# A change to a kernel

A Trainium2 kernel in raw Bass. Each change is traced through the code before it is run; then its result is given, and at the end why.

## The inputs

From the reference program:

~~~python
D_MODEL = 1024
BATCH = 1
SEQ = 512
DEPTH = 1
CONV_CH = D_MODEL
CONV_WIDTH = 31
N_HEADS = 16
HEAD_DIM = 64
ATTN_DIM = N_HEADS * HEAD_DIM
DILATION_GROUPS = ((128, 1), (512, 4), (2048, 16))
ATTN_BLOCK = 128
D_FF = 2816
FFN_CONV_WIDTH = 3
EPS = 1e-6
SPLITS = (2 * CONV_CH, 2 * CONV_CH + ATTN_DIM, 2 * CONV_CH + 2 * ATTN_DIM, 2 * CONV_CH + 3 * ATTN_DIM)
IN_COLS = 2 * CONV_CH + 3 * ATTN_DIM + 2 * D_MODEL
DEPTH_2 = 2
CHUNK = 64
Q_BLOCK = 128
N_MIXERS = 3
HEAD_DIM_2 = D_MODEL // N_HEADS
INNER = N_HEADS * HEAD_DIM_2
IDX_HEADS = 8
IDX_DIM = 64
TOPK_MAX = 256
DIFF_HEADS = N_HEADS // 2
DIFF_DIM = HEAD_DIM_2
ROPE_THETA = 10000.0
LN_EPS = 1e-5
RMS_EPS = 1e-5
ALPHA = (2.0 * DEPTH_2) ** 0.25
BETA = (8.0 * DEPTH_2) ** -0.25
A_IN = 4 * INNER + IDX_HEADS * IDX_DIM + IDX_HEADS + IDX_DIM
B_IN = 4 * INNER
C_IN = 4 * INNER
_drawn_inputs = setup_inputs
def setup_inputs(seed=0):
    out = dict(first_inputs(seed))
    for name, value in second_inputs(seed + 1).items():
        if name != "x":
            out[name + "_2"] = value
    return out
def setup_inputs(seed=0):
    import zlib
    import numpy as np
    out = dict(_drawn_inputs(seed))
    spreads = {}
    factors = {'gate_b': 8.0, 'conv_b': 3.847, 'q_norm_g': 3.914, 'k_norm_g': 3.407, 'ffn_conv_b': 3.867}
    for name, (base, spread) in spreads.items():
        noise = np.random.default_rng([zlib.crc32(name.encode()), seed]).standard_normal(out[name].shape)
        drawn = base * np.exp(spread * noise) if base else spread * noise
        out[name] = __import__('jax').numpy.asarray(drawn.astype(out[name].dtype))
    for name, factor in factors.items():
        out[name] = (out[name] * factor).astype(out[name].dtype)
    return out
~~~

## The kernel

This version passes the check below. Parts that the changes do not touch are left out, as marked.

~~~python
from contextlib import ExitStack
import math
import numpy as np
import concourse.bass as bass
from concourse import mybir
ALU = mybir.AluOpType
ACT = mybir.ActivationFunctionType
F32 = mybir.dt.float32
F32R = mybir.dt.float32r
I32 = mybir.dt.int32
P = 128
S = 512
D = 1024
KT = D // P
NT = S // P
HEADS = 16
PAIRS = HEADS // 2
# ... lines 18 to 24 left out
ALPHA = (2.0 * 2) ** 0.25
# ... lines 26 to 30 left out
EXTRA = 5
AFTER_SCORES = (3, 4, 7)
AFTER_WEIGHTS = (5, 6)
RAWS, LOWS = 2, 4
# ... lines 35 to 38 left out
FIRST_HALVED = {"out_a": 4, "out_b": 4}
# ... lines 40 to 47 left out
for _n, _w in (("norm1_g", KT), ("gate_b", 2 * KT), ("conv_w", KT * TAPS), ("conv_b", KT), ("conv_norm_g", KT),
               ("q_norm_g", 1), ("k_norm_g", 1), ("norm2_g", KT), ("ffn_w0", 2 * FT), ("ffn_w1", 2 * FT),
               ("ffn_w2", 2 * FT), ("ffn_b", 2 * FT), ("ln_g0", KT), ("ln_g1", KT), ("ln_b0", KT), ("ln_b1", KT),
# ... lines 51 to 69 left out
def stick_order():
    return head_order("qb", "kb", "gb", (1, 1, 0, 1, 1, 1, 2, 1))
# ... lines 72 to 80 left out
def chunk_plan():
    plan = []
    for c in range(KT):
        plan += [("aval", c), ("agate", c)]
    plan += [("v", c) for c in range(KT)]
    plan += gate_order()
    plan += [("attn_out", c) for c in range(KT)]
    plan += [("conv_out", c) for c in range(KT)]
    plan += [("out", c) for c in range(KT)]
    plan += ffn_order()
    plan += [("kiwi", 0)] + [("qi", c) for c in range(4)]
    plan += [("va", c) for c in range(KT)]
    plan += dsa_order()
    plan += [("out_a", c) for c in range(KT)]
    plan += [("vb", c4 + 4 * half) for c4 in range(4) for half in range(2)]
    plan += stick_order()
    plan += [("out_b", c) for c in range(KT)]
    return plan
def more_slots(key):
    if key[0] in ("attn_out", "out_a", "out_b") and key[1] == 3:
        return key[0], AFTER_SCORES[-1:]
    if key[0] in FIRST_HALVED and key[1] >= FIRST_HALVED[key[0]]:
        return key[0], AFTER_SCORES + AFTER_WEIGHTS
    return ("out_a", AFTER_SCORES + AFTER_WEIGHTS) if key[0] == "vb" else (None, ())
def slot_plan(plan):
    users = {s: -1 for s in range(3 + EXTRA)}
    slots, before = [], []
    for c, key in enumerate(plan):
        s = min((0, 1, 2) + more_slots(key)[1], key=lambda s: (users[s], s))
        slots.append(s)
        before.append(users[s] if users[s] >= 0 else None)
        users[s] = c
    return slots, before
def low_plan(slots):
    used = {s: -1 for s in range(LOWS + EXTRA)}
    lows, before = [], []
    for c, slot in enumerate(slots):
        s = LOWS + slot - 3 if slot >= 3 else min(range(LOWS), key=lambda s: used[s])
        lows.append(s)
        before.append(used[s] if used[s] >= 0 else None)
        used[s] = c
# ... lines 122 to 128 left out
def through(tokens):
    return max([at for _, _, at in tokens], default=0.0)
class Engine:
# ... lines 132 to 137 left out
    def wait(self, tokens):
        for sem, value, at in tokens:
            self.time = max(self.time, at)
            if self.reached.get(sem.name, 0) < value:
                self.reached[sem.name] = value
                self.queue.append(lambda e, s=sem, v=value: e.wait_ge(s, v))
    def run(self, fn, after=(), cost=0.1):
# ... lines 145 to 147 left out
        self.queue.append(lambda e: fn(e).then_inc(self.sem, 1))
        return (self.sem, self.count, self.time + LAG)
    def silent(self, fn, after=(), cost=0.0):
        self.wait(after)
        self.time += cost
        self.queue.append(fn)
# ... lines 154 to 160 left out
class Bank:
# ... lines 162 to 166 left out
    def release(self, tokens):
        self.free = tokens
        self.pending = False
class Block:
    def __init__(self, nc, ctx, io):
        self.nc = nc
        self.io = io
        base = nc.sbuf_base + 31 & ~31
        self.arena = ctx.enter_context(nc.sbuf_tensor("arena", [P, 212832 // 4], F32))
        K = 1024
        def at(name, kib, shape, dt=F32):
            return nc.alloc_sbuf_tensor_at(name, [P] + shape, dt, offset=base + int(kib * K))
        self.w_raw = [at(f"w_raw{i}", 4 * i, [CHUNK]) for i in range(RAWS)]
        self.w_hi = [at(f"w_hi{i}", 12 + 4 * i, [CHUNK], F32R) for i in range(3)]
        self.w_lo = [at(f"w_lo{i}", a, [CHUNK], F32R) for i, a in enumerate((8, 24, 28, 32))]
        for i, a in enumerate((140, 148, 156, 164, 36)):
            self.w_hi.append(at(f"w_hi{3 + i}", a, [CHUNK], F32R))
# ... lines 184 to 189 stand in the diff
        self.r1v = at("r1v", 92, [PAIRS, NT, P])
        self.gates = at("gates", 108, [2 * KT, S])
        self.late_gates = at("late_gates", 180, [LATE_GATES, S])
        self.hid_hi = [at("hid0_hi", 108, [KT, S], F32R), self.x_hi]
        self.hid_lo = [at("hid0_lo", 124, [KT, S], F32R), self.x_lo]
        self.o_hi = at("o_hi", 108, [KT, S], F32R)
        self.o_lo = at("o_lo", 124, [KT, S], F32R)
        self.qi_both = [[at(f"qi_both{c}{a}", 108 + 4 * c + 2 * a, [S], F32R) for a in range(2)] for c in range(4)]
# ... lines 198 to 219 left out
        self.both = at("both", 187.5, [P])
# ... lines 221 to 227 left out
        self.half = [at(f"half{s}", 184 + 2 * s, [S]) for s in range(2)]
# ... lines 229 to 233 left out
        self.shift = [at(f"shift{k}", 188 + k, [HALF]) for k in range(KT)]
# ... lines 235 to 253 left out
        self.act = Engine(sem("act_done"))
        self.dve = Engine(sem("dve_done"))
# ... lines 256 to 259 left out
        self.plan = chunk_plan()
        self.phase_done = {}
        self.slots, self.slot_before = slot_plan(self.plan)
# ... lines 263 to 268 left out
        self.chunk_done = {}
# ... lines 270 to 282 left out
    def load(self, slot, out, in_, after=(), by=None):
        by = by or self.sp
        if slot not in self.dma_sems:
            self.dma_sems[slot] = [self.sem("dma_" + slot), 0]
        entry = self.dma_sems[slot]
        entry[1] += 16
        by.silent(lambda e: e.dma_start(out, in_).then_inc(entry[0], 16), after, 0.1)
        self.dma_time = max(self.dma_time, by.time) + max(0.5, out.shape[0] * size(out) * 4 / 270e3)
        return (entry[0], entry[1], self.dma_time + 2.0)
    def mm(self, out, lhsT, rhs, start, stop, after=(), signal=False, resumed=False):
# ... lines 293 to 296 left out
    def turn(self, out, in_, ident, after=(), signal=False):
# ... lines 298 to 300 left out
    def a_op(self, out, in_, func, after=(), **kw):
        return self.act.run(lambda e: e.activation(out, in_, func, **kw), after, 0.07 + size(out) * 0.00086 + 0.09 * len(kw))
# ... lines 303 to 308 left out
    def v_copy(self, out, in_, after=()):
        return self.dve.run(lambda e: e.tensor_copy(out, in_), after, 0.07 + size(out) * 0.0008)
    def v_tt(self, out, a, b, op, after=()):
# ... lines 312 to 320 left out
    def v_stt(self, out, a, s, b, op0, op1, after=()):
        cost = 0.07 + size(out) * 0.00115
        if not (banked(a) or banked(b)):
            cost = self.meet(self.dve, after, cost)
        return self.dve.run(lambda e: e.scalar_tensor_tensor(out, a, s, b, op0, op1), after, cost)
    def v_fill(self, out, value, after=()):
        return self.dve.run(lambda e: e.memset(out, value), after, 0.07 + size(out) * 0.0006)
    def p_tt(self, out, a, b, op, after=()):
        cost = self.meet(self.pool, after, 0.06 + size(out) * 0.00233)
        return self.pool.run(lambda e: e.tensor_tensor(out, a, b, op), after, cost)
    def p_copy(self, out, in_, after=()):
        return self.p_ts(out, in_, 1.0, 0.0, ALU.mult, ALU.add, after)
    def copy(self, out, in_, after=()):
# ... lines 334 to 337 left out
    def p_ts(self, out, a, s1, s2, op0, op1, after=()):
        cost = self.meet(self.pool, after, 0.25 + size(out) * 0.0008)
        return self.pool.run(lambda e: e.tensor_scalar(out, a, s1, s2, op0, op1), after, cost)
    def tt(self, out, a, b, op, after=()):
# ... lines 342 to 344 left out
        return (self.v_tt if by_dve < by_pool else self.p_tt)(out, a, b, op, after)
# ... lines 346 to 376 left out
    def start(self, steps, time=None):
        self.resume(self.pe.time if time is None else time, steps)
    def resume(self, time, steps):
        self.now = time
        wait = next(steps, None)
        if wait is not None:
            self.n_due += 1
            due = time + wait if isinstance(wait, (int, float)) else max(time, through(wait))
            self.due.append((due, self.n_due, steps))
# ... lines 386 to 399 left out
    def know(self, table, key):
        while key not in table:
            yield 0.3
        return table[key]
# ... lines 404 to 425 left out
    def loads(self):
        while self.n_dma < len(self.plan):
# ... lines 428 to 430 left out
            w = chunk_width(self.plan[c])
            self.chunk_in[c] = self.load(f"w{c % RAWS}", self.w_raw[c % RAWS][:, 0:w], self.io["weights"][c, :, 0:w], after)
            self.n_dma += 1
        self.n_streams -= 1
    def slot_ready(self, c, before):
        after = [(yield from self.know(self.chunk_in, c))]
        if self.slots[c] >= 3:
            scores, weights = yield from self.know(self.phase_done, more_slots(self.plan[c])[0])
            after += yield from self.know(scores if self.slots[c] in AFTER_SCORES else weights, HEADS - 1)
        if before is not None:
            after.append((yield from self.know(self.chunk_done, before)))
        return after
    def highs(self):
        for c in range(2, len(self.plan)):
            after = yield from self.slot_ready(c, self.slot_before[c])
            yield after
            w = chunk_width(self.plan[c])
# ... lines 448 to 450 left out
    def lows_stream(self):
        for c in range(2, len(self.plan)):
            after = yield from self.slot_ready(c, self.low_before[c])
            yield after
            if c < FIRST_SUBTRACTED or self.plan[c][0] in SUBTRACTED or self.plan[c] in SEAMS:
# ... lines 456 to 461 left out
    def subtract(self, c, after):
        w = chunk_width(self.plan[c])
        raw, hi, lo = self.w_raw[c % RAWS], self.w_hi[self.slots[c]], self.w_lo[self.lows[c]]
        for n in range(2):
            part = slice(w // 2 * n, w // 2 * (n + 1))
            behind = c < FIRST_SUBTRACTED - 2 or self.pool.time > self.now + 1.0 and self.dve.time < self.now + 0.3
            tok = (self.v_tt if behind else self.p_tt)(lo[:, part], raw[:, part], hi[:, part].bitcast(F32), ALU.subtract, after)
# ... lines 469 to 473 left out
    def add(self, c, after):
        raw, lo = self.w_raw[c % RAWS][:, :], self.w_lo[self.lows[c]][:, :]
# ... lines 476 to 480 left out
        self.chunk_lo[c] = [self.add_by_dma(f"add{self.lows[c]}", lo, self.io["weights"][c], [minus])]
# ... lines 482 to 490 left out
    def take(self, key):
        c = self.n_used
        assert self.plan[c] == key, (c, self.plan[c], key)
        self.n_used += 1
        return c
    def finish_tile(self, key, c, b, tok, evict):
        self.chunk_done[c] = tok
# ... lines 498 to 500 left out
    def unit(self, c, b, k, hi, lo, ready, last, signal=False):
# ... lines 502 to 507 left out
    def tiles(self, keys, hi, lo, ready, evict, n_k=KT):
# ... lines 509 to 523 left out
    def two_tiles(self, keys, hi, lo, ready, evict, n_k=KT, known=None, late=(), may=None, used=None):
        cs, bs = [], []
        def begin(key):
            cs.append(self.take(key))
            bs.append(self.bank())
# ... lines 529 to 531 left out
        for k, n in order:
# ... lines 533 to 536 left out
            second = used is not None and n == len(keys) - 1
            tok = self.unit(cs[n], bs[n], k, hi, lo, ready, False, second)
            if second:
                used[k] = [tok]
# ... lines 541 to 555 left out
        for key, c, b in zip(list(keys) + list(late), cs, bs):
            tok = self.unit(c, b, n_k - 1, hi, lo, ready, True)
            self.finish_tile(key, c, b, tok, evict)
            if used is not None and c == cs[-1]:
                used[n_k - 1] = [tok]
            self.tick()
            yield
    def half_tiles(self, keys, hi, lo, ready, evict):
        cs = [self.take(key) for key in keys]
        for half in range(2):
            cols = slice(HALF * half, HALF * (half + 1))
            for key, c in zip(keys, cs):
# ... lines 568 to 582 left out
                if half == 1:
                    self.chunk_done[c] = tok
    def move_values(self, src, out, t, scale, after):
# ... lines 586 to 591 left out
        return self.a_op(out, src, ACT.Identity, after, scale=scale[:, t:t + 1])
    def values(self, name, ready, v_all, out_ready, scale, own=()):
        for half in range(2):
            moved, banks = [], []
            for c4 in range(4):
                c = self.take((name, 4 * half + c4))
                for j in range(2):
                    k = 2 * c4 + j
                    for t in range(NT):
                        if k == 0:
                            if own:
                                self.acquire(own[t])
                            banks.append(own[t] if own else self.bank())
# ... lines 605 to 608 left out
                        if end:
                            self.chunk_done[c] = tok
                        if k == KT - 1:
# ... lines 612 to 615 left out
                            b.release([done])
                            moved.append(done)
# ... lines 618 to 622 left out
    def value_unit(self, c, j, k, t, b, ready, signal):
        wh, wl = self.w_hi[self.slots[c]], self.w_lo[self.lows[c]]
        cols = slice(j * S, (j + 1) * S)
        toks = slice(t * P, (t + 1) * P)
        last = k == KT - 1
        x_hi, x_lo = self.x_hi[:, k, toks], self.x_lo[:, k, toks]
        self.mm(b.ap[:, :], x_hi, wh[:, cols], k == 0, False, ready + [self.got(self.chunk_hi, c)])
        self.mm(b.ap[:, :], x_lo, wh[:, cols], False, False)
        return self.mm(b.ap[:, :], x_hi, wl[:, cols], False, last, self.got(self.chunk_lo, c), signal=last or signal)
    def half_values(self, name, x_ready, v_all):
        cs, moved = {}, {half: [] for half in range(2)}
        orders = [[(k, half, t) for k in range(KT) for half in range(2) for t in (0, 1)],
                  [(k, half, t) for half in range(2) for k in range(KT) for t in (2, 3)]]
        for n, order in enumerate(orders):
            banks = {}
            for k, half, t in order:
# ... lines 639 to 647 left out
                if end:
                    self.chunk_done[c] = tok
                if k == KT - 1:
# ... lines 651 to 655 left out
                    b.release([done])
                    moved[half].append(done)
# ... lines 658 to 661 left out
    def column_sums(self, b, col, acc, start, last, after, tiles=range(NT)):
# ... lines 663 to 667 left out
    def rsqrt(self, m, gy, t, ready):
        g, y = gy[:, 0, :], gy[:, 1, :]
        tok = self.v_ts(y.bitcast(I32), m.bitcast(I32), -0.5, MAGIC, ALU.mult, ALU.add, [ready])
        tok = self.v_tt(g, m, y, ALU.mult, [tok])
        both = t.rearrange("p (o n) -> p o n", o=1).to_broadcast([P, 2, t.shape[-1]])
        for n in range(3):
            tok = self.v_stt(t, g, -0.5, y, ALU.mult, ALU.mult, [tok])
            if n < 2:
                tok = self.v_stt(gy, both, 1.5, gy, ALU.add, ALU.mult, [tok])
            else:
                tok = self.v_stt(y, t, 1.5, y, ALU.add, ALU.mult, [tok])
        return tok
    def rsqrt_by_tables(self, m, y, t, ready):
        tok = self.a_op(y, m, ACT.Ln, [ready])
        tok = self.a_op(y, y, ACT.Exp, [tok], scale=-0.5)
        tok = self.v_tt(t, y, y, ALU.mult, [tok])
        tok = self.v_stt(t, t, -0.5, m, ALU.mult, ALU.mult, [tok])
        return self.v_stt(y, t, 1.5, y, ALU.add, ALU.mult, [tok])
    def keep_busy(self, n):
        b = yield from self.bank_soon()
        for i in range(n):
            tok = self.mm(b.ap[:, :], self.tri[:, :], self.x_hi[:, 0, :], True, True, self.x_ready[(0, 1)], signal=i == n - 1)
        b.release([tok])
    def spread(self, b, y, after, tiles=range(NT)):
# ... lines 692 to 696 left out
    def rms(self, acc, ready, eps, gy):
        yield ready
        b = yield from self.bank_soon()
        tok = self.column_sums(b, 0, acc, True, True, ready)
        yield [tok]
        m, t = self.stat_m, self.stat_t
        tok = self.v_ts(m, b.ap[:, 0:NT], eps, None, ALU.add, after=[tok])
        b.release([tok])
        tok = self.rsqrt(m, gy, t, tok)
# ... lines 706 to 710 left out
    def parts(self, hi, lo, src, ready, after=(), scale=None):
        ready = list(ready) + list(after)
        yield ready
        if scale is None:
            t_hi = self.a_op(hi, src, ACT.Copy, ready)
            yield [t_hi]
            t_lo = (self.v_tt if self.act_full else self.tt)(lo, src, hi.bitcast(F32), ALU.subtract, ready + [t_hi])
        else:
            t_hi = self.a_op(hi, src, ACT.Identity, ready, scale=scale)
            yield [t_hi]
            t_lo = self.v_stt(lo, src, scale, hi.bitcast(F32), ALU.mult, ALU.subtract, ready + [t_hi])
        return [t_hi, t_lo]
    def stacked(self, tiles, src, ready, scale=1.0, low=None):
# ... lines 724 to 727 left out
        func = ACT.Copy if isinstance(scale, float) else ACT.Identity
# ... lines 729 to 732 left out
        for a in range(2):
# ... lines 734 to 736 left out
            reads.append(self.v_stt(lo, src[own[a], :], by[a], hi.bitcast(F32), ALU.mult, ALU.subtract, ready + [his[a]]))
# ... lines 738 to 746 left out
    def zero_rows(self, tiles, after):
        self.k_lo = tiles
        self.zeros_ready = []
        for pair in tiles:
            for a in range(2):
                out = pair[a][:, :].bitcast(F32)
                self.zeros_ready.append(self.pool.run(lambda e, out=out: e.memset(out, 0.0), after, 0.3))
    def constants(self):
# ... lines 755 to 766 left out
        self.row_min = [self.cols(NT) for _ in range(2)]
        self.row_sum = [self.cols(NT) for _ in range(2)]
        self.row_inv = [self.cols(NT) for _ in range(2)]
        self.top8 = [self.cols(8) for _ in range(NT)]
# ... lines 771 to 773 left out
        for j in range(4):
            self.pads_ready.append(self.v_fill(self.pad_lo[:, j, 0:PAD], 0.0))
            self.pads_ready.append(self.v_fill(self.pad_hi[:, j, 0:PAD], 0.0))
# ... lines 777 to 781 left out
    def load_x(self, j, after=()):
        return self.load(f"x{j}", self.r1[:, 2 * j:2 * j + 2, :], self.io["x"][:, 2 * j:2 * j + 2, :], after)
    def first_norm(self):
        x_in, early = {}, {}
        def load_half(c, half, by=None):
            cols = slice(half * S, (half + 1) * S)
            early[(c, half)] = self.load(f"early{c}{half}", self.w_raw[c][:, cols], self.io["weights"][c, :, cols], by=by)
        def load_tile(k):
            x_in[k] = self.load(f"x_tile{k}", self.r1[:, k, :], self.io["x"][:, k, :])
        load_tile(0)
        g_in = self.load("norm1_g", self.vec[:, 0:KT], self.io["vectors"][:, 0:KT])
# ... lines 793 to 801 left out
        self.vec_in = self.load("vec", self.vec[:, KT:], self.io["vectors"][:, KT:])
        self.n_dma = 2
        self.full_ready = None
        self.ident_in = self.load("ident", self.ident[:, :], self.io["matrices"][:, 0:P])
# ... lines 806 to 955 left out
        after = [tok] + (yield from self.know(self.wide_ready, "h"))
# ... lines 957 to 966 left out
    def head_columns(self, kind, pp):
# ... lines 968 to 970 left out
        for half in range(2):
            c = self.take((kind, pp, half))
            wh, wl = self.w_hi[self.slots[c]], self.w_lo[self.lows[c]]
            for n in range(2):
# ... lines 975 to 978 left out
                for i in range(4):
                    k = 4 * half + i
                    cols = slice(2 * P * i, 2 * P * (i + 1))
                    for j in range(2):
# ... lines 983 to 986 left out
                        x_hi, x_lo = self.x_hi[:, k, toks], self.x_lo[:, k, toks]
# ... lines 988 to 1008 left out
        t1 = self.a_op(rows, b.ap[:, :], ACT.Copy, [tok] + free)
# ... lines 1010 to 1024 left out
        tok = self.v_stt(m3, m3, 1.0 / 64, inv2, ALU.mult, ALU.mult, self.first_rows + [t3] + self.wide_ready["h"])
        tok = self.v_ts(mean, mean, 1e-6, None, ALU.add, after=[tok])
        tok = self.rsqrt(mean, self.pair_gy, w, tok)
        tok = self.v_tt(y3, y3, inv, ALU.mult, [tok])
# ... lines 1029 to 1066 left out
    def soft_min(self, h, i, b, off, tok):
# ... lines 1068 to 1070 left out
        bias, ready = self.bias(h, i)
        src = b.ap[:, off:off + n]
        low = self.row_min[s][:, i:i + 1]
        def fn(e):
            return e.tensor_tensor_reduce(pr, src, bias, 1.0, 3e38, ALU.add, ALU.min, low)
        return self.dve.run(fn, [tok] + ready + self.t_done.get(h - 2, []), 0.07 + n * 0.00106)
    def soft_exp(self, h, i, tok):
        s = h % 2
        pr = self.prob[s][:, self.OFF[i]:self.OFF[i] + P * (i + 1)]
        return self.a_op(pr, pr, ACT.Exp, [tok], scale=-1.0, bias=self.row_min[s][:, i:i + 1],
                         accum_out=self.row_sum[s][:, i:i + 1])
    def scores_a(self, h):
# ... lines 1083 to 1088 left out
        b0.release([t3])
# ... lines 1090 to 1095 left out
        b1.release([t0])
# ... lines 1097 to 1102 left out
    def scores_b(self, h):
# ... lines 1104 to 1108 left out
        t1 = self.soft_min(h, 1, b0, 0, k1)
        b0.release([t1])
# ... lines 1111 to 1133 left out
    def turn_parts(self, h, b, a, n, tok, js):
        hi, lo = self.pt_hi[:, a:a + n], self.pt_lo[:, a:a + n]
        after = [tok] + self.pv_done.get(h - 1, [])
# ... lines 1137 to 1141 left out
        t2 = self.v_tt(lo, b.ap[:, 0:n], hi.bitcast(F32), ALU.subtract, after + [t])
        b.release([t2])
# ... lines 1144 to 1163 left out
    def split_v(self, p, v_all):
        after = (yield from self.know(self.v_ready, p)) + self.pv_done.get(2 * p - 1, [])
        yield after
        his, toks = [], []
        for a in range(2):
# ... lines 1169 to 1171 left out
            his.append((hi, lo, src, self.a_op(hi, src, ACT.Copy, after)))
        for hi, lo, src, t in his:
            yield [t]
            toks += [t, (self.v_tt if self.act_full else self.tt)(lo, src, hi.bitcast(F32), ALU.subtract, after + [t])]
        self.v_split[p] = toks
    def weigh(self, h, hi, lo, ready, b):
        p, a = h // 2, h % 2
        self.acquire(b)
        self.pe.wait(self.got(self.v_split, p))
# ... lines 1181 to 1190 left out
        def steps():
# ... lines 1192 to 1199 left out
            t2 = self.v_tt(out[own, :], b.ap[own, :], half[own, :], ALU.add, [t] + after)
            self.half_free[a] = [t2]
            b.release([t2])
            self.o_ready.setdefault(p, []).append(t2)
# ... lines 1204 to 1206 left out
    def fill(self, n):
        for _ in range(n):
# ... lines 1209 to 1213 left out
        if tokens is None or any(b.pending for b in banks):
            return math.inf
        return max([through(tokens)] + [through(b.free) for b in banks])
    def weave(self, streams, total=None, reserve=0, slack=0, ahead=None):
# ... lines 1218 to 1221 left out
        while waiting:
# ... lines 1223 to 1226 left out
            times = [self.ripe(*ask()) for ask, _ in waiting]
            n = times.index(min(times))
# ... lines 1229 to 1245 left out
    def reset_heads(self, name):
# ... lines 1247 to 1249 left out
        self.bias_used, self.p_ready, self.v_split, self.o_ready, self.half_free = {}, {}, {}, {}, {}
        self.exps, self.pt_ready, self.os_ready = {}, {}, {}
    def heads(self, v_all, *amounts):
        b0, b1 = self.sbank
        t0, t1 = self.tbank
        def weights(h):
            if all((h, j) in self.pt_ready for j in range(NT)) and h // 2 in self.v_split:
                return [t for j in range(NT) for t in self.pt_ready[(h, j)]] + self.v_split[h // 2]
# ... lines 1258 to 1278 left out
    def may_score(self, h):
        bias = [self.bias(h, i)[1] for i in range(NT)]
        if h // 2 in self.qk_ready and None not in bias and (h < 2 or h - 2 in self.t_done):
            return [t for ts in bias for t in ts] + self.qk_ready[h // 2]
    def fetch_alibi(self, h):
        if h < HEADS and h not in self.alibi_in:
            s = h % 2
            self.alibi_in[h] = self.load(f"alibi{s}", self.alibi[s][:, :], self.io["alibi"][h], self.bias_used.get(h - 2, []))
    def first_mixers(self):
# ... lines 1288 to 1302 left out
        for _ in self.two_tiles(glu[0:2], self.h, self.hl, ready, self.glu_evict):
            pass
        for _ in self.tiles(glu[2:], self.h, self.hl, ready, self.glu_evict):
            pass
        self.ring = self.psum
        for _ in self.values("v", ready, self.r1v, lambda: self.h_ready[KT - 1] + self.wide_ready["h"], self.h_inv):
# ... lines 1309 to 1318 left out
        def work():
# ... lines 1320 to 1324 left out
            yield from self.two_tiles(gate_order()[-2:], self.h, self.hl, ready, self.gate_evict, used=self.h_used)
# ... lines 1326 to 1332 left out
        self.bias = lambda h, i: (self.alibi[h % 2][:, 384 - P * i:S], [self.alibi_in[h]] if h in self.alibi_in else None)
        self.before_scores = lambda h: self.fetch_alibi(h + 1)
        self.o_out = lambda p: (self.r1[:, p, :], self.v_split[p])
# ... lines 1336 to 1338 left out
    def first_o(self, p):
        h_used = yield from self.know(self.h_used, p)
        self.os_ready[p] = yield from self.parts(self.x_hi[:, p, :], self.x_lo[:, p, :], self.r1[:, p, :], self.o_ready[p],
                                                 h_used)
    def attn_evict(self, key, b, tok):
        g = KT + key[1]
        after = [tok, (yield from self.know(self.gate_ready, g))]
        yield after
        gt = self.gate(g)
        t = self.v_stt(gt, gt, 1.0, b.ap[:, :], ALU.add, ALU.mult, after)
        b.release([t])
        self.y_b[key[1]] = t
    def first_out(self):
        x_in = [self.load_x(j, self.got(self.os_ready, 2 * j) + self.got(self.os_ready, 2 * j + 1)) for j in range(4)]
        a_ready = {}
        def conv_norm():
            for c in range(KT):
                yield from self.pad_known(c)
            bank, bt, _ = yield from self.rms(self.ext[2][:, :], [self.conv_sq], 1e-6, self.stat_gy)
            yield [bt]
            for k in range(KT):
                t = self.v_stt(self.r0[:, k, :], self.r0[:, k, :], self.v("conv_norm_g", k), bank.ap[:, :], ALU.mult, ALU.mult,
                               [bt, self.conv_done[k]])
                if k == KT - 1:
                    bank.release([t])
                self.start(conv_silu(k, t), self.now)
                yield 1.45
        def conv_silu(k, t):
# ... lines 1367 to 1372 left out
            t = self.v_stt(r, th, 1.0, r, ALU.add, ALU.mult, [t, t2])
# ... lines 1374 to 1378 left out
        for _ in self.tiles([("attn_out", c) for c in range(3, KT)], self.h, self.hl, lambda k: o_ready[k], self.attn_evict):
            pass
        o_used = self.chunk_done[self.n_used - 1]
        m_ready = {}
        def conv_evict(key, b, tok):
            c = key[1]
            ga, gb = self.gate(c), self.gate(KT + c)
            t = self.v_stt(ga, ga, 1.0, b.ap[:, :], ALU.add, ALU.mult, [tok, self.gate_ready[c]])
            b.release([t])
            t = self.v_stt(gb, gb, 2.0, ga, ALU.mult, ALU.add, [t, (yield from self.know(self.y_b, c))])
            m_ready[c] = yield from self.parts(self.x_hi[:, c, :], self.x_lo[:, c, :], gb, [t], [o_used])
        for _ in self.tiles([("conv_out", c) for c in range(KT)], lambda k: self.a_hi[:, k, :], lambda k: self.a_lo[:, k, :],
                            lambda k: self.got(a_ready, k), conv_evict):
            pass
        a_used = [self.chunk_done[self.n_used - 1]]
        self.sum_ready, self.h2_ready, self.sq_tok = {}, {}, {}
        def out_evict(key, b, tok):
            c = key[1]
            x = self.r1[:, c, :]
            t = self.v_stt(x, b.ap[:, :], 0.25, x, ALU.mult, ALU.add, [tok, x_in[c // 2]])
            b.release([t])
# ... lines 1400 to 1403 left out
        def square(c, x, t):
# ... lines 1405 to 1407 left out
            else:
# ... lines 1409 to 1411 left out
                self.sq_tok[c] = self.v_tt(acc, acc, sq, ALU.add, [t2, before])
        keys = [("out", c) for c in range(KT)]
        ready = lambda k: self.got(m_ready, k)
        for _ in self.two_tiles(keys[0:2], self.h, self.hl, ready, out_evict):
            pass
        for _ in self.tiles(keys[2:], self.h, self.hl, ready, out_evict):
            pass
    def feed_forward(self):
        wide = self.ext[0][:, :]
        def norm():
            tok = yield from self.know(self.sq_tok, KT - 1)
            b, t, _ = yield from self.rms(self.ext[2][:, :], [tok], 1e-6, self.stat_gy)
            yield [t]
            t = self.a_op(wide, b.ap[:, :], ACT.Copy, [t])
            b.release([t])
# ... lines 1427 to 1430 left out
        def up_evict(key, b, tok):
# ... lines 1432 to 1440 left out
            t = self.v_tt(z, b.ap[:, :], wide, ALU.mult, after)
            b.release([t])
            yield [t]
            t = self.a_op(u, z, ACT.Identity, [t] + after, scale=self.v("ffn_w2", n), bias=self.v("ffn_b", n))
            yield [t]
            t = self.v_stt(u[:, 2:S], z[:, 0:S - 2], self.v("ffn_w0", n), u[:, 2:S], ALU.mult, ALU.add, [t])
            t = self.v_stt(u[:, 1:S], z[:, 0:S - 1], self.v("ffn_w1", n), u[:, 1:S], ALU.mult, ALU.add, [t])
# ... lines 1448 to 1453 left out
            t2 = self.v_stt(z, z, 1.0, u, ALU.add, ALU.mult, [t2])
            prod, val = z, (yield from self.know(val_ready, i))
            yield [t2, val]
            t2 = self.v_tt(prod, z, self.r0[:, s + 1, :], ALU.mult, [t2, val])
            g = [a <= i < e for a, e in GROUPS].index(True)
# ... lines 1459 to 1463 left out
        def down_evict(key, b, tok):
            g, c = key[1], key[2]
            x = self.r1[:, c, :]
            t = self.v_stt(x, b.ap[:, :], 0.5, x, ALU.mult, ALU.add, [tok, self.sum_ready[c]])
            b.release([t])
            self.sum_ready[c] = t
            if g == len(GROUPS) - 1:
                self.x_ready[c] = yield from self.parts(self.x_hi[:, c, :], self.x_lo[:, c, :], x, [t], down_used[1])
# ... lines 1472 to 1476 left out
        for g, (a, e) in enumerate(GROUPS):
            lo_at = 0 if g == 0 else order.index(("down", g - 1, KT - 1)) + 1
            keys = order[lo_at:order.index(("down", g, 0))]
            if g == 0:
                for _ in self.two_tiles(keys[0:2], *up_args):
                    pass
                keys = keys[2:]
            for _ in self.tiles(keys, *up_args):
# ... lines 1485 to 1488 left out
            if g == len(GROUPS) - 1:
                for _ in self.two_tiles(keys[0:2], *args):
                    pass
                keys = keys[2:]
            for _ in self.tiles(keys, *args):
                pass
            down_used[g] = [self.chunk_done[self.n_used - 1]]
    def rope(self, j, b, tok, scale, rows):
# ... lines 1497 to 1504 left out
        t1 = self.v_stt(out[r, :], b.ap[r, :], scale, self.cos[r, :], ALU.mult, ALU.mult, [tok, moved, self.cos_in] + free)
        b.release([t1])
        yield [moved, self.sin_in]
        t2 = self.p_tt(sh[r, :], sh[r, :], self.sin[r, :], ALU.mult, [moved, self.sin_in])
        yield [t1, t2]
        return self.v_tt(out[r, :], out[r, :], sh[r, :], ALU.add, [t1, t2])
    def index_evict(self, key, b, tok):
        kind, c = key
        if kind == "qi":
# ... lines 1514 to 1517 left out
            toks, _ = yield from self.stacked(self.qi_both[c], self.rope_set[j][1], [t] + self.hid_used)
# ... lines 1519 to 1527 left out
        t1 = self.a_op(self.ki_both[0:64, :], src, ACT.Copy, [t] + self.hid_used)
        t2 = self.a_op(self.ki_both[64:128, :], src, ACT.Copy, [t] + self.hid_used)
        yield [t1]
        hi = self.ki_both[0:64, :].bitcast(F32)
        t3 = self.v_tt(self.ki_lo[0:64, :], src, hi, ALU.subtract, [t, t1] + self.hid_used)
        t4 = self.v_tt(self.ki_lo[64:128, :], src, hi, ALU.subtract, [t, t1])
        self.rope_free[0] = [t2, t4]
        self.qi_ready["ki"] = [t1, t2, t3, t4]
    def index_weights(self, wcol, tw):
# ... lines 1537 to 1545 left out
        wb.release([self.wi_ready])
# ... lines 1547 to 1554 left out
        t1 = self.v_fill(self.select[:, 0:P], 0.0)
        self.select_ready[0] = [self.v_fill(self.select[0:64, 64:P], BIG, [t1])]
        self.blank[0] = t0
    def index_scores(self):
        t0 = self.got(self.blank, 0)
        tok = {i: t0 for i in range(1, NT)}
        rel_free = {}
        def add(n, i, hd, b, t):
# ... lines 1563 to 1566 left out
            b.release([t])
# ... lines 1568 to 1570 left out
            tok[i] = self.v_stt(acc, rel, self.wi[:, c:c + 1], acc, ALU.mult, ALU.add, [t, tok[i], self.wi_ready])
# ... lines 1572 to 1593 left out
    def choose(self):
        tok = dict(self.score_done)
        for _ in range(K_TOP // 8):
# ... lines 1597 to 1612 left out
    def silu_gate(self, p, b, tok):
        g = self.r1[:, p, :]
        after = [tok] + self.x_ready[p]
# ... lines 1616 to 1618 left out
        t = self.v_stt(g, g, 1.0, b.ap[:, :], ALU.add, ALU.mult, [t, tok])
        b.release([t])
        self.gate_ready[p] = t
    def gated(self, p):
        o = self.r0[:, p, :]
        after = self.o_ready[p] + [(yield from self.know(self.gate_ready, p))]
        yield after
        t = (self.v_tt if self.act_full else self.tt)(o, o, self.r1[:, p, :], ALU.mult, after)
        after = [t for j in (0, 1) for t in self.rope_free.get(j, [])] if p >= 6 else []
        toks = yield from self.parts(self.o_hi[:, p, :], self.o_lo[:, p, :], o, [t], after)
        self.os_ready[p] = toks
    def sparse_mixer(self):
        self.hid_used = [self.chunk_done[self.n_used - 1]]
# ... lines 1632 to 1636 left out
        self.cos_in = self.load("cos", self.cos[:, :], self.io["rope"][0], self.hid_used)
        self.sin_in = self.load("sin", self.sin[:, :], self.io["rope"][1], self.hid_used)
# ... lines 1639 to 1644 left out
        for _ in self.two_tiles(keys[0:2], self.h, self.hl, ready, self.index_evict):
            pass
        for _ in self.tiles(keys[2:], self.h, self.hl, ready, self.index_evict):
            pass
        self.half_o = [self.ext[0], self.ext[0]]
        self.o_out = lambda p: (self.r0[:, p, :], self.v_split[p])
        self.finish = self.gated
        done = {}
        def evict(key, b, tok):
# ... lines 1654 to 1660 left out
            toks, _ = yield from self.stacked_pair(p, j, self.rope_set[j][1], [t])
# ... lines 1662 to 1671 left out
        self.dense = work()
        self.n_filled = 0
        self.in_heads = True
        self.pt_free = lambda: self.know(self.rope_free, 3)
        self.index_scores()
        self.beside = self.choose()
        self.bias = lambda h, i: (self.select[:, self.OFF[i]:self.OFF[i] + P * (i + 1)], self.select_ready.get(i))
        self.before_scores = lambda h: None
        self.heads(self.r0v, 32 * KT + 24, 8, 6)
# ... lines 1681 to 1686 stand in the diff
        n = HALF * len(halves)
# ... lines 1688 to 1697 stand in the diff
        if c == KT - 1:
            before = yield from self.know(u_sq, (c - 1, halves[0]))
            t1, t2 = t, self.a_op(sq, u, ACT.Square, [t, before])
        elif c == 0:
            after = [t] + self.half_free[0] + self.half_free[1] + list(self.gate_ready.values())
            t1 = self.a_op(su, u, ACT.Copy, after)
            t2 = self.a_op(acc, u, ACT.Square, after)
        else:
            before = yield from self.know(u_sq, (c - 1, halves[0]))
            t2 = self.a_op(sq, u, ACT.Square, [t, before])
            t1 = self.tt(su, su, u, ALU.add, [t, u_sum[(c - 1, halves[0])]])
            yield [t2]
            t2 = self.v_tt(acc, acc, sq, ALU.add, [t2, before])
        for half in halves:
            u_sum[(c, half)], u_sq[(c, half)] = t1, t2
    def project_and_norm(self, name, begun, *norm):
        self.shift_used = {}
        if not self.last_norm:
            self.x_ready = {}
# ... lines 1717 to 1722 stand in the diff
        for _ in self.tiles([(name, c) for c in range(begun, first)], hi, lo, lambda k: os_ready[k], self.mix_evict):
            pass
        self.half_tiles([(name, c) for c in range(first, KT)], hi, lo, lambda k: os_ready[k], self.mix_evict)
    def half_norm(self, half, u_ready, u_sum, u_sq, g, bias, finish, paces):
        most, end = (KT - 2, half), (KT - 1, half)
        t_u = yield from self.know(u_sum, most)
        t_q = yield from self.know(u_sq, most)
        yield [t_u, t_q]
        tiles = range(2 * half, 2 * half + 2)
        cols = slice(HALF * half, HALF * (half + 1))
# ... lines 1733 to 1742 left out
        if half and self.last_norm:
            yield from self.keep_busy(8)
        yield [t]
        t1 = self.v_copy(mu, b.ap[:, 2 * half:2 * half + 2], [t])
        w_done = self.v_tt(w, mu, mu, ALU.mult, [t1])
        t = self.v_tt(m, b.ap[:, NT + 2 * half:NT + 2 * half + 2], w, ALU.subtract, [t, w_done])
        b.release([t])
        t = self.v_ts(m, m, 0.0, 4e-5, ALU.max, ALU.add, [t])
        t = self.rsqrt_by_tables(m, y, s, t) if self.last_norm else self.rsqrt(m, self.stat_gy[:, :, 2 * half:2 * half + 2], s, t)
        t_n = self.v_stt(w, mu, -1.0, y, ALU.mult, ALU.mult, [t])
        yield [t]
        rb = yield from self.bank_soon()
        tr = self.spread(rb, self.stat_y, [t], tiles)
        nb = yield from self.bank_soon()
        tn = self.spread(nb, self.stat_w, [t_n], tiles)
        for k in range(KT):
            tok = u_ready[(k, half)]
            yield [tr, tok]
            self.start(finish(k, half, self.v(g, k), self.v(bias, k), (rb, tr), (nb, tn), tok), self.now)
            yield paces[half]
    def next_x(self, k, half, g, bias, rates, shifts, tok):
        cols = slice(HALF * half, HALF * (half + 1))
        (rb, tr), (nb, tn) = rates, shifts
        u, hi, lo = self.r0[:, k, cols], self.x_hi[:, k, cols], self.x_lo[:, k, cols]
        t = self.v_stt(u, u, g, rb.ap[:, cols], ALU.mult, ALU.mult, [tr, tok])
        if k == KT - 1:
            rb.release([t])
        t = self.v_stt(u, nb.ap[:, cols], g, u, ALU.mult, ALU.add, [tn, t])
        if k == KT - 1:
            nb.release([t])
        yield [t]
        t1 = self.a_op(hi, u, ACT.Identity, [t], bias=bias)
        yield [t1]
        t2 = self.v_stt(lo, u, bias, hi.bitcast(F32), ALU.add, ALU.subtract, [t1])
        self.x_ready[(k, half)] = [t1, t2]
    def result(self, k, half, g, bias, rates, shifts, tok):
        cols = slice(HALF * half, HALF * (half + 1))
# ... lines 1780 to 1785 stand in the diff
            nb.release([t1])
        yield [tr, tok]
        t = self.v_stt(u, u, g, rb.ap[:, cols], ALU.mult, ALU.mult, [tr, tok])
# ... lines 1789 to 1795 stand in the diff
    def z_parts(self, s):
        b0, b1, b2 = self.z_banks[s]
        return {0: b0.ap[:, 0:512], 1: b1.ap[:, 0:384], 3: b1.ap[:, 384:512], 2: b2.ap[:, 0:256]}
    def z_tiles(self, h):
        p = h // 2
        q, k, k_lo = self.q_both[p % 2][h % 2], self.k_both[p % 2][h % 2], self.k_lo[p % 2][h % 2]
        z = self.z_parts(h % 2)
        banks = self.z_banks[h % 2]
        self.pe.wait(self.got(self.qk_ready, p) + [self.never_ready])
# ... lines 1805 to 1828 left out
    def softplus_piece(self, h, n, o, src, t, free):
        so = self.soft[:, o:o + src.shape[1]]
        t1 = self.v_ts(so, src, 40.0, None, ALU.min, after=[t] + free)
        yield [t1]
        t2 = self.a_op(so, so, ACT.Exp, [t1])
        t2 = self.a_op(so, so, ACT.Ln, [t2], bias=1.0)
        yield [t2]
        t3 = self.v_tt(so, src, so, ALU.max, [t2])
# ... lines 1837 to 1840 left out
        after = [t3] + ((yield from self.know(self.sums_done, h - 1)) if h else [])
        hi, lo = self.sp_hi[:, o:o + src.shape[1]], self.sp_lo[:, o:o + src.shape[1]]
# ... lines 1843 to 1845 left out
        t2 = self.v_tt(lo, so, hi.bitcast(F32), ALU.subtract, after + [t])
# ... lines 1847 to 1851 left out
    def softplus_both(self, h, after):
        yield after
        t = self.v_tt(self.both[:, :], self.soft[:, 1152:1280], self.soft[:, 896:1024], ALU.add, after)
# ... lines 1855 to 1857 left out
    def stick_sums(self, h):
# ... lines 1859 to 1890 left out
        def piece(o, w, src, after, b, js, ready):
# ... lines 1892 to 1895 left out
            t3 = self.v_tt(lo, src, hi.bitcast(F32), ALU.subtract, [t2] + after)
            b.release([t3])
# ... lines 1898 to 1900 left out
    def stick_gate(self, p, b, tok):
        g, s = self.r1[:, p, :], self.ext[1 + p % 2][:, :]
        after = [tok] + self.x_ready[(p, 1)] + ([(yield from self.know(self.gate_ready, p - 2))] if p >= 2 else [])
        yield after
        if p < PAIRS - 1:
# ... lines 1906 to 1908 left out
            b.release([t2])
        else:
            t2 = self.a_op(g, b.ap[:, :], ACT.Copy, after, scale=-1.0)
            b.release([t2])
# ... lines 1913 to 1916 left out
        t = self.a_op(s, s, ACT.Ln, [t], bias=1.0)
        yield [t, t2]
        t = self.v_tt(s, s, g, ALU.max, [t, t2])
# ... lines 1920 to 1922 left out
        self.gate_ready[p] = self.v_stt(g, g, -2.0, s, ALU.mult, ALU.mult, [t])
    def stick_mixer(self):
        self.v_ready, self.gate_ready = {}, {}
        self.reset_heads("out_b")
# ... lines 1927 to 1933 left out
        never_in = self.load("never", self.never[:, :], self.io["matrices"][:, 3 * P:4 * P], turned)
# ... lines 1935 to 1941 left out
        def evict(key, b, tok):
            kind, p = key
            if kind == "gb":
# ... lines 1945 to 1948 left out
            b.release(reads)
# ... lines 1950 to 1957 left out
        def work():
            yield from self.tiles(stick_order(), self.h, self.hl, ready, evict)
            yield from self.two_tiles([("out_b", 0), ("out_b", 1)], lambda k: self.o_hi[:, k, :], lambda k: self.o_lo[:, k, :],
                                      lambda k: self.got(self.os_ready, k), self.mix_evict, KT, self.os_ready, [("out_b", 2), ("out_b", 3)], last_head)
# ... lines 1962 to 1964 left out
        vb_used = [self.chunk_done[self.n_used - 1]]
# ... lines 1966 to 1990 left out
        def weights(h):
            if h in self.a_ready and h // 2 in self.v_split:
                return [t for ts in self.a_ready[h].values() for t in ts] + self.v_split[h // 2]
# ... lines 1994 to 2000 left out
    def build(self):
        self.stored = []
        self.y_b = {}
        self.first_norm()
        self.first_mixers()
        self.first_out()
        self.feed_forward()
        self.sparse_mixer()
        self.last_norm = False
# ... lines 2010 to 2016 stand in the diff
    with ExitStack() as ctx:
        block = Block(nc, ctx, io)
        block.build()
        engines = ctx.enter_context(nc.Block())
        @engines.sync
        def _(e):
            block.sp.play(e)
        @engines.tensor
        def _(e):
            block.pe.play(e)
        @engines.scalar
        def _(e):
            block.act.play(e)
        @engines.vector
        def _(e):
            block.dve.play(e)
        @engines.gpsimd
        def _(e):
# ... lines 2035 to 2052 left out
def weight_columns(key, inputs):
# ... lines 2054 to 2066 left out
    if kind in ("qb", "kb", "gb"):
        return w_b[0], {"qb": 0, "kb": D, "gb": 3 * D}[kind] + c * P
    return (inputs["w_out_a_2"][0] if kind == "out_a" else inputs["w_out_b_2"][0]), c * P
def pack_weights(inputs):
    plan = chunk_plan()
    out = np.zeros((len(plan), P, CHUNK), np.float32)
    for n, key in enumerate(plan):
# ... lines 2074 to 2115 left out
def kernel(**inputs):
# ... lines 2117 to 2129 left out
    io = {name: nc.dram_tensor("in_" + name, a.shape, F32, kind="ExternalInput").ap() for name, a in arrays.items()}
    io["out"] = nc.dram_tensor("out_y", (P, KT, S), F32, kind="ExternalOutput").ap()
    build_program(nc, io)
# ... lines 2133 to 2135 left out
~~~

## The check

Each version is built for the chip and then run in the instruction-level simulator with its race detector on. The run must end, and the outputs must be finite and agree with the reference within bounds. A version can fail by a data race, a semaphore race, a deadlock, NaN or inf, wrong values, a read of memory that it has not written, or a refusal by the build. The simulator fills memory that was never written with NaN and refuses most reads of bytes that still belong to an earlier tile. The race detector takes semaphore waits and drains, with what follows from them, as order. Queue order serves between TensorE's matmuls and transposes, except in the row-tile case below; on another engine it does not order a compute instruction's write after an earlier compute instruction's read, whatever the distance. It also counts as data races, when nothing orders them, two engines on one PSUM bank and 32-partition quadrant, reads included; two matmuls from different row tiles of one tiling mode into one bank and quadrant; and two Pool instructions in which different Q7 cores both read or both write the same 16 partitions, the cores being counted from each operand's start partition. A wait on an engine's compute instruction covers its earlier compute instructions. Most reads of SBUF or PSUM bytes last written under another tensor's name are refused, padding included.

## Change 1, to the kernel above

~~~diff
--- before.py
+++ after.py
@@ -184,6 +184,7 @@
             self.w_lo.append(at(f"w_lo{LOWS + i}", a + 4, [CHUNK], F32R))
         self.x_hi = at("x_hi", 44, [KT, S], F32R)
         self.x_lo = at("x_lo", 60, [KT, S], F32R)
+        self.x_sums = at("x_sums", 44, [KT, S])
         self.r0 = at("r0", 76, [KT, S])
         self.r0v = at("r0v", 76, [PAIRS, NT, P])
         self.r1 = at("r1", 92, [KT, S])
@@ -1681,6 +1682,13 @@
         self.fill(1000)
     def begin_norm(self):
         self.u_ready, self.u_sum, self.u_sq = {}, {}, {}
+        self.x_sum, self.x_summed = {}, ()
+    def sum_x(self, used):
+        for c in self.x_summed:
+            hi, lo = self.x_hi[:, c, :].bitcast(F32), self.x_lo[:, c, :].bitcast(F32)
+            yield [used]
+            self.x_sum[c] = [self.p_tt(self.x_sums[:, c, :], hi, lo, ALU.add, [used])]
+            yield 1.4
     def mix_evict(self, key, b, t, halves=(0, 1)):
         c = key[1]
         u_ready, u_sum, u_sq = self.u_ready, self.u_sum, self.u_sq
@@ -1688,10 +1696,12 @@
         cols = slice(HALF * halves[0], HALF * halves[0] + n)
         su, sq, acc = self.ext[0][:, cols], self.ext[1][:, cols], self.ext[2][:, cols]
         u = self.r0[:, c, cols]
-        t = self.v_stt(u, self.x_hi[:, c, cols].bitcast(F32), 2.0 * ALPHA, b.ap[:, 0:n], ALU.mult, ALU.add,
-                       [t] + self.v_split[PAIRS - 1])
+        summed = (yield from self.know(self.x_sum, c)) if c in self.x_summed else []
+        x = self.x_sums[:, c, cols] if summed else self.x_hi[:, c, cols].bitcast(F32)
+        t = self.v_stt(u, x, 2.0 * ALPHA, b.ap[:, 0:n], ALU.mult, ALU.add, [t] + self.v_split[PAIRS - 1] + summed)
         b.release([t])
-        t = self.v_stt(u, self.x_lo[:, c, cols].bitcast(F32), 2.0 * ALPHA, u, ALU.mult, ALU.add, [t])
+        if not summed:
+            t = self.v_stt(u, self.x_lo[:, c, cols].bitcast(F32), 2.0 * ALPHA, u, ALU.mult, ALU.add, [t])
         for half in halves:
             u_ready[(c, half)] = t
         yield [t]
@@ -1717,6 +1727,9 @@
         self.ring = self.psum
         for half in range(2):
             self.start(self.half_norm(half, self.u_ready, self.u_sum, self.u_sq, *norm))
+        if self.last_norm:
+            self.x_summed = range(FIRST_HALVED[name], KT)
+            self.start(self.sum_x(self.chunk_done[self.plan.index(("gb", PAIRS - 1))]))
         hi, lo = (lambda k: self.o_hi[:, k, :]), (lambda k: self.o_lo[:, k, :])
         os_ready = self.os_ready
         first = FIRST_HALVED[name]
@@ -1780,6 +1793,20 @@
         (rb, tr), (nb, tn) = rates, shifts
         u, shift = self.r0[:, k, cols], self.shift[k][:, :]
         after = [tn] + ((yield from self.know(self.shift_used, k)) if half else [])
+        if k % 3 == 1 if half else k >= KT - 2:
+            yield [tr, tn, tok] + after
+            t = self.v_stt(u, u, g, rb.ap[:, cols], ALU.mult, ALU.mult, [tr, tok])
+            if k == KT - 1:
+                rb.release([t])
+            t = self.v_stt(u, nb.ap[:, cols], g, u, ALU.mult, ALU.add, [t] + after)
+            if k == KT - 1:
+                nb.release([t])
+            self.shift_used[k] = [t]
+            yield [t]
+            t = self.a_op(u, u, ACT.Identity, [t], bias=bias)
+            yield [t]
+            self.stored.append(self.load(f"y{k}_{half}", self.io["out"][:, k, cols], u, [t]))
+            return
         yield after
         t1 = self.a_op(shift, nb.ap[:, cols], ACT.Identity, after, scale=g, bias=bias)
         if k == KT - 1:
@@ -1789,7 +1816,7 @@
         if k == KT - 1:
             rb.release([t])
         yield [t, t1]
-        t = (self.v_tt if half and k % 3 == 1 else self.p_tt)(u, u, shift, ALU.add, [t, t1])
+        t = self.p_tt(u, u, shift, ALU.add, [t, t1])
         self.shift_used[k] = [t]
         yield [t]
         self.stored.append(self.load(f"y{k}_{half}", self.io["out"][:, k, cols], u, [t]))
@@ -2010,7 +2037,7 @@
         self.project_and_norm("out_a", 3, "ln_g0", "ln_b0", self.next_x, (2.0, 1.5))
         self.stick_mixer()
         self.last_norm = True
-        self.project_and_norm("out_b", 4, "ln_g1", "ln_b1", self.result, (1.5, 0.4))
+        self.project_and_norm("out_b", 4, "ln_g1", "ln_b1", self.result, (1.2, 0.4))
         self.settle()
         self.sp.wait(self.stored)
 def build_program(nc, io):
~~~

### Trace

1. The hunks.
- Hunk 1: new F32 tensor `x_sums` at 44 KiB, shape [KT, S], 16 KiB, on exactly the bytes of `x_hi` (F32R, 44 to 60 KiB).
- Hunk 2: `begin_norm` resets `x_sum` and `x_summed`; new `sum_x` has Pool write `x_sums[:, c]` from `x_hi` + `x_lo` after the token `used`.
- Hunk 3: `mix_evict` reads `x_sums` for c in `x_summed` and drops the second `v_stt`.
- Hunk 4: for the last norm, `x_summed = range(4, 8)`; `sum_x` starts on `chunk_done` of ("gb", 7).
- Hunks 5 and 6: `result` gains a branch without `shift`, touching `u`, banks `rb` and `nb`, `shift_used`; the old branch always adds with `p_tt`.
- Hunk 7: pace of half 0 goes from 1.5 to 1.2.

2. Is the token there, and does it cover TensorE's reads of `x_hi[:, 4..7]`? `stick_mixer` runs `tiles(stick_order(), ...)` before the `out_b` tiles, and `finish_tile` sets `self.chunk_done[c] = tok`. `project_and_norm("out_b", 4, ...)` comes after `stick_mixer`, so the key exists, given that `gb` keys are ("gb", p) as `kind, p = key` shows. `head_order` is left out, so whether ("gb", 7) is the last key of `stick_order` is not printed. `stick_gate` treats `p == PAIRS - 1` as the special last gate. After the stick tiles, the `out_b` tiles read `o_hi` and `o_lo`, not `x_hi`. The `vb` matmuls precede them on TensorE, and the check says a wait on an engine's compute instruction covers its earlier compute instructions. If qb 7 or kb 7 followed gb 7, the token would not cover them; that stays an unprinted risk.

3. Do other readers of `x_hi[:, 4..7]` remain after the overwrite? `keep_busy` reads `self.x_hi[:, 0, :]`, bytes 44 to 46 KiB, untouched since c starts at 4 (52 KiB upward). `mix_evict` for c = 0..3 reads `x_hi[:, c]` and `x_lo[:, c]`; these run inside `stick_mixer`, with `x_summed` either `()` or, if resumed later, `range(4, 8)`, which excludes them. For c = 4..7 all reads go through `x_sums`. `next_x` is not used in the last norm. So no read under the name `x_hi` meets bytes last written as `x_sums`.

4. The Pool instruction itself. `p_tt(x_sums[:, c, :], hi, lo, ALU.add, [used])` has three SBUF operands, F32, 128 partitions from partition 0, 512 elements each. Output and `hi` cover identical bytes, element for element, in one instruction: the read under `x_hi` finds bytes written as `x_hi` by `next_x`. The four instructions use disjoint free ranges, c = 4, 5, 6, 7, and each core keeps its own 16 partitions, so the rule on different Q7 cores does not trigger. Is the read ordered after `next_x`'s writes? The gb 7 tile's matmuls consumed all eight k of `x_hi` and `x_lo` after their `ready` tokens, and `used` follows them. The earlier ACT and DVE writes of those bytes are covered by the same chain. The trace does not settle from the skill pages how the build treats an F32 alias over F32R bytes, but no F32R matmul reads `x_sums`, and the kernel already overlays `gates` (F32) on `o_hi` (F32R).

5. Values in `mix_evict`. Old: u = 2α·hi + b, then u += 2α·lo. New: u = 2α·(hi + lo) + b, differing by rounding only. The DVE read waits on `summed`, the Pool token. `b.release([t])` still follows the only read of the bank. One PSUM input, one SBUF input: legal. `summed` is a one-element list, so `if summed` is true for c = 4..7. The removed `v_stt` carried only a wait on `[t]`; `u_ready` now holds the first `t`, the last writer of `u`. For `out_a`, `x_summed` stays `()` if `begin_norm` runs before it; the calls are left out, but the `u_ready` tables need them too.

6. Build-time progress. `mix_evict` is already a generator, so `know` may yield there; `sum_x` is started before the tiles and depends only on an earlier TensorE token. Pool's sum waits on TensorE's past, so no semaphore cycle forms with banks held by waiting evicts.

7. Branch selection. `k % 3 == 1 if half else k >= KT - 2` gives the new branch for half 0 at k = 6, 7 and half 1 at k = 1, 4, 7. The old branch serves half 0 at k = 0..5 and half 1 at k = 0, 2, 3, 5, 6. Values: u·g·r, plus n·g, plus bias, equal to the old u·g·r + (n·g + bias). Waits: the second `v_stt` has `[t] + after`, which holds `tn`; ACT waits on `t`; the store waits on ACT. `shift_used[k]` is set in both branches. Half 1, k = 6, old branch: ACT writes `shift[6]`, unused in half 0, after a DVE token; `shift[6]` at 194 KiB was previously first written after `[tn]` alone, and half 1's `tn` is later on TensorE. Closed.

8. Is bank `nb` now read by two engines without order? The old code had only ACT reading `nb` (`t1 = self.a_op(shift, nb.ap[:, cols], ...)`) and only DVE reading `rb`. The new branch reads `nb` on DVE. The Trainium skill, "PSUM — Partial Sum Buffer", states that ScalarE and VectorE reading the same bank and quadrant together collide, even at disjoint columns, and the check counts this as a race. `half_norm` takes one `nb` per half and hands it to all eight `finish` calls.

9. Half 0 by hand. k = 0..5: ACT reads `nb[:, 0:256]` after `[tn]`. k = 6: DVE reads it after `[t, tn]`, where `t` is DVE's own and waited on `tr` and `tok`. `tok = u_ready[(6, 0)]` is a DVE token from `mix_evict`. A wait on ACT's `t1` of k = 5 would have to reach DVE indirectly. `t1` is awaited only by the final add, `p_tt(u, u, shift, ALU.add, [t, t1])`, on Pool. DVE's neighbours in this window are half 1's `mix_evict` (`acc += sq` waits on ACT's Square) and `half_norm`'s chain; such a wait could cover k = 5's `t1` by emission order, which is not certain.

10. Half 1 by hand, where cover is thinner. k = 0: ACT reads `nb[:, 256:512]` after `tn` and a Pool token. k = 1, pace 0.4 later: DVE reads the same bank after `t`, `tn` and `shift_used[1]`, the Pool add of half 0. That add was issued in half 0 and covers ACT only up to half 0's `t1`. By now `mix_evict` and `rsqrt_by_tables` are finished, since `tr` follows them, so DVE has no later wait on ACT: hunk 6 removed the one `v_tt` that waited on `t1`, and the remaining DVE instructions wait on `tr`, `tok`, `tn` and half 0 tokens. Conversely, ACT's k = 0 read cannot wait on DVE's k = 1 read unless issued after k = 1's bias op; it is started first. So ACT's k = 0 read and DVE's k = 1 read of `nb` are unordered.

11. A possible second fault. At k = 7, `nb.release([t])` now carries only a DVE token, so the bank's next TensorE writer may not be ordered after all of ACT's reads in half 0 (k = 0..5). Half 1's banks or `keep_busy` may take that bank; the ring is left out.

12. Weighing. The `x_sums` alias closes on names, order and values, apart from the unprinted `head_order`. The cross-engine read of `nb` is possible in half 0 and holds on the printed waits in half 1, independent of timing since the detector judges order. The release gap is the same class. The forecast is a data race on PSUM bank `nb`.

Verdict before the run: it fails with a data race (chance of passing: 6 in 100).

### Result

The version failed with a data race.

~~~text
PsumBankConflict: PSUM bank conflict (core 0): DVE READ(bank2) and the earlier Activation READ(bank2) both use PSUM bank 2, partitions 0-31, and nothing orders them: the earlier instruction is Activation instruction #1403 and engine DVE is only synchronized with Activation instructions through #1401.
Prior Instruction I-12981 : ACT Activation out=[dt.float32@shift5_154_set:[[256, 128], [1, 256]]] in=[dt.float32@bank2_set:[[512, 128], [1, 256]], dt.float32@vec_157_set+503:[[509, 128], [1, 1]], dt.float32@vec_157_set+487:[[509, 128], [1, 1]], 0] func=ActivationFunctionType.Identity  update:S[act_done]++1
Current Instruction I-17093 : DVE TensorScalarPtr wait:S[dve_done]>=1835 out=[dt.float32@r0_71_set+3072:[[4096, 128], [1, 256]]] in=[dt.float32@bank2_set:[[512, 128], [1, 256]], dt.float32@vec_157_set+488:[[509, 128], [1, 1]], dt.float32@r0_71_set+3072:[[4096, 128], [1, 256]]] op0=AluOpType.mult reverse0=False op1=AluOpType.add reverse1=False apply_transpose=False is_tensor_scalar_addr=False is_scalar_tensor_tensor=True is_tensor_tensor_scan=False negate_second_output=False  update:S[dve_done]++1
~~~

## Trying a fix

Steps 8 and 9 found this: `shift5` is k = 5's ACT read (#1403), `r0`+3072 is k = 6's DVE read, and DVE knows ACT through #1401. Every `nb` read must wait on the previous one, in both directions; the chain also covers steps 10 and 11.

~~~diff
--- before.py
+++ after.py
@@ -1722,5 +1722,5 @@
             u_sum[(c, half)], u_sq[(c, half)] = t1, t2
     def project_and_norm(self, name, begun, *norm):
-        self.shift_used = {}
+        self.shift_used, self.nb_read = {}, {}
         if not self.last_norm:
             self.x_ready = {}
@@ -1799,5 +1799,6 @@
             if k == KT - 1:
                 rb.release([t])
-            t = self.v_stt(u, nb.ap[:, cols], g, u, ALU.mult, ALU.add, [t] + after)
+            t = self.v_stt(u, nb.ap[:, cols], g, u, ALU.mult, ALU.add, [t] + after + self.nb_read.get(half, []))
+            self.nb_read[half] = [t]
             if k == KT - 1:
                 nb.release([t])
@@ -1809,5 +1810,6 @@
             return
         yield after
-        t1 = self.a_op(shift, nb.ap[:, cols], ACT.Identity, after, scale=g, bias=bias)
+        t1 = self.a_op(shift, nb.ap[:, cols], ACT.Identity, after + self.nb_read.get(half, []), scale=g, bias=bias)
+        self.nb_read[half] = [t1]
         if k == KT - 1:
             nb.release([t1])
~~~

Each read of a half's `nb` now waits on the read emitted before it, so ACT and DVE alternate in order and the release token at k = 7 covers the earlier reads. Waits name only instructions already emitted, so no cycle forms. Likely k = 7 is emitted last, as its start is paced last. A later race that the stop hid, in half 1 or the stores, is the remaining risk; a pass is expected. Chance of passing: 88 in 100.

The patched version passed the check.

The run confirms that ordered `nb` reads clear the check; the patched version was not run on a chip. It cures the fault but adds more order than needed: successive ACT reads now wait on each other too, so "Every `nb` read must wait on the previous one" is too strong. "Alternate" is false: half 0 has ACT at k = 0..5, then DVE at 6 and 7. "Likely k = 7 is emitted last" guesses at left-out scheduling.

## Why change 1 failed

The rule comes from the check and from the Trainium skill, "PSUM — Partial Sum Buffer": two engines on one bank and 32-partition quadrant need order, reads included. Before the change, inside `result`, ACT alone read `nb` and DVE alone read `rb`. Hunk 5 gave DVE some of the `nb` reads, with no wait on ACT's reads of that bank. The skill page states that on a chip such reads, when they overlap in time, raise `PSUM_COLLISION` and mostly return wrong data; no run here shows whether they overlap.

The trace in hindsight. Step 9 named the reported pair but left its cover uncertain; the message settles that there was none. Step 10's half 1 pair is not in the message, and no run tested it alone.

Step 10's "the one `v_tt` that waited on `t1`" is one line of code, not one instruction: it served three tiles, half 1 at k = 1, 4, 7, which hunk 5 already sends to the new branch.

Steps 2, 5, 9, 10 and 11 rested on left-out lines (`head_order`, the `begin_norm` calls, emission order, the ring). Step 4 leaned partly on an existing overlay. The patched version keeps `x_sums` and passes, which settles steps 2 to 5 for the simulator. For step 11, DVE's release token in the patched version follows the ACT reads through the chain of waits, provided that k = 7 is emitted last.

To carry over. When a change moves some reads of a shared PSUM bank to another engine, list every engine that reads or writes that bank across the loop's trips and look for order, by a direct wait or through other waits, between each cross-engine pair that shares a 32-partition quadrant. Check too that the bank's release token covers both readers.
